# Conditioning (adaLN) projection at kernel start: first four blocks, product order, and start-up loads

A Trainium2 kernel in raw Bass, reviewed for correctness before it was run.

## The reference

~~~python
import jax, jax.numpy as jnp
from jax import lax
import numpy as np
D_MODEL = 1024
BATCH = 1
SEQ = 512
DEPTH = 1
DSA_HEADS = 8
DSA_HEAD_DIM = 64
DSA_WIDTH = DSA_HEADS * DSA_HEAD_DIM
IDX_HEADS = 8
IDX_DIM = 64
TOPK_MAX = 256
Q_BLOCK = 128
ROPE_THETA = 10000.0
GDN_HEADS = 8
GDN_DK = 64
GDN_DV = 64
GDN_QK_WIDTH = GDN_HEADS * GDN_DK
GDN_V_WIDTH = GDN_HEADS * GDN_DV
CONV_WIDTH = 4
CONV_CH = 2 * GDN_QK_WIDTH + GDN_V_WIDTH
CHUNK = 64
N_GROUPS = 4
EXPERTS_PER_GROUP = 4
N_EXPERTS = N_GROUPS * EXPERTS_PER_GROUP
TOP_K_IN_GROUP = 2
D_EXPERT = 256
NORM_EPS = 1e-6
SPLIT_SIZES = (DSA_WIDTH, DSA_WIDTH, DSA_WIDTH, IDX_HEADS * IDX_DIM, IDX_DIM, IDX_HEADS,
               GDN_QK_WIDTH, GDN_QK_WIDTH, GDN_V_WIDTH, GDN_V_WIDTH, GDN_HEADS, GDN_HEADS,
               D_MODEL, D_MODEL)
D_IN = sum(SPLIT_SIZES)
kernel_name = "hybrid_dsa_gdn_hmoe_block"
def rms_norm(x, w):
    xf = x.astype(jnp.float32)
    y = xf * lax.rsqrt(jnp.mean(xf * xf, axis=-1, keepdims=True) + NORM_EPS)
    return (y * w.astype(jnp.float32)).astype(x.dtype)
def l2_normalize(x):
    xf = x.astype(jnp.float32)
    return xf * lax.rsqrt(jnp.sum(xf * xf, axis=-1, keepdims=True) + NORM_EPS)
def rope_tables(positions, dim):
    inv_freq = ROPE_THETA ** (-jnp.arange(0, dim, 2, dtype=jnp.float32) / dim)
    ang = positions.astype(jnp.float32)[..., None] * inv_freq
    return jnp.cos(ang), jnp.sin(ang)
def apply_rope(x, cos, sin):
    x1, x2 = jnp.split(x.astype(jnp.float32), 2, axis=-1)
    return jnp.concatenate([x1 * cos - x2 * sin, x2 * cos + x1 * sin], axis=-1).astype(x.dtype)
def dsa_attention(q, k, v, qi, ki, wi, n_keep):
    B, S, H, Dh = q.shape
    nb = S // Q_BLOCK
    key_pos = jnp.arange(S)
    idx_scale = (IDX_HEADS * IDX_DIM) ** -0.5
    att_scale = Dh ** -0.5
    ki32 = ki.astype(jnp.float32)
    b_idx = jnp.arange(B)[:, None, None]
    def to_blocks(t):
        return t.reshape((B, nb, Q_BLOCK) + t.shape[2:]).swapaxes(0, 1)
    def block(args):
        q_b, qi_b, wi_b, start = args
        qpos = start + jnp.arange(Q_BLOCK)
        causal = key_pos[None, :] <= qpos[:, None]
        logits = jnp.einsum('bqhd,bsd->bqhs', qi_b.astype(jnp.float32), ki32)
        score = jnp.einsum('bqh,bqhs->bqs', wi_b.astype(jnp.float32), jax.nn.relu(logits)) * idx_scale
        score = jnp.where(causal[None], score, -jnp.inf)
        _, sel = lax.top_k(score, n_keep)
        k_sel = k[b_idx, sel].astype(jnp.float32)
        v_sel = v[b_idx, sel].astype(jnp.float32)
        valid = sel <= qpos[None, :, None]
        s = jnp.einsum('bqhd,bqkhd->bhqk', q_b.astype(jnp.float32), k_sel) * att_scale
        s = jnp.where(valid[:, None], s, -jnp.inf)
        p = jax.nn.softmax(s, axis=-1)
        o = jnp.einsum('bhqk,bqkhd->bqhd', p, v_sel)
        return o.astype(q.dtype)
    starts = jnp.arange(nb) * Q_BLOCK
    out = lax.map(block, (to_blocks(q), to_blocks(qi), to_blocks(wi), starts))
    return out.swapaxes(0, 1).reshape(B, S, H, Dh)
def causal_conv_silu(x, w):
    S = x.shape[1]
    xp = jnp.pad(x, ((0, 0), (CONV_WIDTH - 1, 0), (0, 0)))
    y = sum(xp[:, j:j + S] * w[j] for j in range(CONV_WIDTH))
    return jax.nn.silu(y)
def gated_delta_chunked(q, k, v, g, beta):
    B, S, H, dk = q.shape
    dv = v.shape[-1]
    N = S // CHUNK
    def chunks(t):
        t = jnp.moveaxis(t, 2, 1)
        t = t.reshape(t.shape[:2] + (N, CHUNK) + t.shape[3:])
        return jnp.moveaxis(t, 2, 0)
    q = chunks(q) * dk ** -0.5
    k, v, g, beta = chunks(k), chunks(v), chunks(g), chunks(beta)
    gc = jnp.cumsum(g, axis=-1)
    tri_incl = jnp.tril(jnp.ones((CHUNK, CHUNK), bool))
    tri_strict = jnp.tril(jnp.ones((CHUNK, CHUNK), bool), -1)
    diff = gc[..., :, None] - gc[..., None, :]
    decay = jnp.where(tri_incl, jnp.exp(jnp.where(tri_incl, diff, 0.0)), 0.0)
    kb = k * beta[..., None]
    vb = v * beta[..., None]
    lmat = jnp.where(tri_strict, jnp.einsum('nbhid,nbhjd->nbhij', kb, k) * decay, 0.0)
    a_mat = jnp.eye(CHUNK, dtype=jnp.float32) + lmat
    rhs = jnp.concatenate([vb, kb * jnp.exp(gc)[..., None]], axis=-1)
    sol = lax.linalg.triangular_solve(a_mat, rhs, left_side=True, lower=True, unit_diagonal=True)
    u, w = sol[..., :dv], sol[..., dv:]
    a_qk = jnp.einsum('nbhid,nbhjd->nbhij', q, k) * decay
    q_g = q * jnp.exp(gc)[..., None]
    k_dec = k * jnp.exp(gc[..., -1:] - gc)[..., None]
    g_last = jnp.exp(gc[..., -1])
    def step(state, xs):
        u_i, w_i, qg_i, aqk_i, kd_i, gl_i = xs
        v_new = u_i - jnp.einsum('bhck,bhkv->bhcv', w_i, state)
        o = jnp.einsum('bhck,bhkv->bhcv', qg_i, state) + jnp.einsum('bhij,bhjv->bhiv', aqk_i, v_new)
        state = state * gl_i[..., None, None] + jnp.einsum('bhck,bhcv->bhkv', kd_i, v_new)
        return state, o
    s0 = jnp.zeros((B, H, dk, dv), jnp.float32)
    _, o = lax.scan(step, s0, (u, w, q_g, a_qk, k_dec, g_last))
    o = jnp.moveaxis(o, 0, 2).reshape(B, H, S, dv)
    return jnp.moveaxis(o, 1, 2)
def hybrid_mixer(h, rope_a, rope_i, w_in, conv_w, a_log, dt_bias, gdn_norm,
                 w_branch_dsa, w_branch_gdn, w_out):
    B, S, _ = h.shape
    offsets = np.cumsum(SPLIT_SIZES)[:-1].tolist()
    (dq, dk_, dv_, iq, ik, iw, gq, gk, gv, gz, gb, ga, gate_a, gate_b) = jnp.split(h @ w_in, offsets, axis=-1)
    cos_a, sin_a = rope_a
    cos_i, sin_i = rope_i
    q = apply_rope(dq.reshape(B, S, DSA_HEADS, DSA_HEAD_DIM), cos_a[:, :, None], sin_a[:, :, None])
    k = apply_rope(dk_.reshape(B, S, DSA_HEADS, DSA_HEAD_DIM), cos_a[:, :, None], sin_a[:, :, None])
    v = dv_.reshape(B, S, DSA_HEADS, DSA_HEAD_DIM)
    qi = apply_rope(iq.reshape(B, S, IDX_HEADS, IDX_DIM), cos_i[:, :, None], sin_i[:, :, None])
    ki = apply_rope(ik, cos_i, sin_i)
    n_keep = min(TOPK_MAX, S // 4)
    y_a = dsa_attention(q, k, v, qi, ki, iw, n_keep).reshape(B, S, DSA_WIDTH)
    y_a = y_a @ w_branch_dsa
    qkv = causal_conv_silu(jnp.concatenate([gq, gk, gv], axis=-1), conv_w)
    cq, ck, cv = jnp.split(qkv, [GDN_QK_WIDTH, 2 * GDN_QK_WIDTH], axis=-1)
    qg = l2_normalize(cq.reshape(B, S, GDN_HEADS, GDN_DK))
    kg = l2_normalize(ck.reshape(B, S, GDN_HEADS, GDN_DK))
    vg = cv.reshape(B, S, GDN_HEADS, GDN_DV).astype(jnp.float32)
    beta = jax.nn.sigmoid(gb.astype(jnp.float32))
    g = -jnp.exp(a_log.astype(jnp.float32)) * jax.nn.softplus(ga.astype(jnp.float32) + dt_bias.astype(jnp.float32))
    o = gated_delta_chunked(qg, kg, vg, g, beta)
    z = gz.reshape(B, S, GDN_HEADS, GDN_DV).astype(jnp.float32)
    o = rms_norm(o, gdn_norm) * jax.nn.silu(z)
    y_b = o.reshape(B, S, GDN_V_WIDTH).astype(h.dtype) @ w_branch_gdn
    merged = jax.nn.sigmoid(gate_a) * y_a + jax.nn.sigmoid(gate_b) * y_b
    return merged @ w_out
def hierarchical_moe(h, w_rg, b_rg, w_re, b_re, w_eg, w_eu, w_ed):
    B, S, D = h.shape
    t = h.reshape(-1, D)
    grp_prob = jax.nn.softmax((t @ w_rg).astype(jnp.float32) + b_rg.astype(jnp.float32), axis=-1)
    g_w, g_id = lax.top_k(grp_prob, 1)
    e_logits = ((t @ w_re).astype(jnp.float32) + b_re.astype(jnp.float32)).reshape(-1, N_GROUPS, EXPERTS_PER_GROUP)
    in_grp = jnp.take_along_axis(e_logits, g_id[:, :, None], axis=1)[:, 0]
    e_prob = jax.nn.softmax(in_grp, axis=-1)
    e_w, e_local = lax.top_k(e_prob, TOP_K_IN_GROUP)
    e_w = e_w / jnp.sum(e_w, axis=-1, keepdims=True)
    e_id = g_id * EXPERTS_PER_GROUP + e_local
    gates = e_w * g_w
    dense_gate = jnp.sum(jax.nn.one_hot(e_id, N_EXPERTS, dtype=jnp.float32) * gates[..., None], axis=1)
    hg = jnp.einsum('td,edf->tef', t, w_eg)
    hu = jnp.einsum('td,edf->tef', t, w_eu)
    act = jax.nn.silu(hg) * hu * dense_gate[..., None].astype(t.dtype)
    y = jnp.einsum('tef,efd->td', act, w_ed)
    return y.reshape(B, S, D)
def setup_inputs(seed: int = 0) -> dict:
    key = jax.random.key(seed)
    ks = jax.random.split(key, 26)
    f32 = jnp.float32
    L, D = DEPTH, D_MODEL
    def nrm(k, shape, scale):
        return jax.random.normal(k, shape, f32) * scale
    dt = jax.random.uniform(ks[9], (L, GDN_HEADS), f32, 0.001, 0.1)
    return {
        "x": nrm(ks[0], (BATCH, SEQ, D), 1.0),
        "c": nrm(ks[1], (BATCH, D), 1.0),
        "positions": jnp.tile(jnp.arange(SEQ, dtype=jnp.int32)[None], (BATCH, 1)),
        "w_ada": nrm(ks[2], (L, D, 6 * D), 0.25 * D ** -0.5),
        "b_ada": nrm(ks[3], (L, 6 * D), 0.01),
        "mix_norm_pre": 1.0 + nrm(ks[4], (L, D), 0.02),
        "mix_norm_post": 1.0 + nrm(ks[5], (L, D), 0.02),
        "w_in": nrm(ks[6], (L, D, D_IN), D ** -0.5),
        "conv_w": nrm(ks[7], (L, CONV_WIDTH, CONV_CH), CONV_WIDTH ** -0.5),
        "a_log": jnp.log(jax.random.uniform(ks[8], (L, GDN_HEADS), f32, 1.0, 16.0)),
        "dt_bias": dt + jnp.log(-jnp.expm1(-dt)),
        "gdn_norm": 1.0 + nrm(ks[10], (L, GDN_DV), 0.02),
        "w_branch_dsa": nrm(ks[11], (L, DSA_WIDTH, D), DSA_WIDTH ** -0.5),
        "w_branch_gdn": nrm(ks[12], (L, GDN_V_WIDTH, D), GDN_V_WIDTH ** -0.5),
        "w_out": nrm(ks[13], (L, D, D), D ** -0.5),
        "ffn_norm_pre": 1.0 + nrm(ks[14], (L, D), 0.02),
        "ffn_norm_post": 1.0 + nrm(ks[15], (L, D), 0.02),
        "w_router_group": nrm(ks[16], (L, D, N_GROUPS), D ** -0.5),
        "b_router_group": nrm(ks[17], (L, N_GROUPS), 0.01),
        "w_router_expert": nrm(ks[18], (L, D, N_EXPERTS), D ** -0.5),
        "b_router_expert": nrm(ks[19], (L, N_EXPERTS), 0.01),
        "w_expert_gate": nrm(ks[20], (L, N_EXPERTS, D, D_EXPERT), D ** -0.5),
        "w_expert_up": nrm(ks[21], (L, N_EXPERTS, D, D_EXPERT), D ** -0.5),
        "w_expert_down": nrm(ks[22], (L, N_EXPERTS, D_EXPERT, D), D_EXPERT ** -0.5),
    }
def reference(x, c, positions, w_ada, b_ada, mix_norm_pre, mix_norm_post, w_in, conv_w, a_log,
              dt_bias, gdn_norm, w_branch_dsa, w_branch_gdn, w_out, ffn_norm_pre, ffn_norm_post,
              w_router_group, b_router_group, w_router_expert, b_router_expert,
              w_expert_gate, w_expert_up, w_expert_down):
    rope_a = rope_tables(positions, DSA_HEAD_DIM)
    rope_i = rope_tables(positions, IDX_DIM)
    c_act = jax.nn.silu(c)
    for l in range(DEPTH):
        mod = (c_act @ w_ada[l] + b_ada[l])[:, None, :]
        shift1, scale1, gate1, shift2, scale2, gate2 = jnp.split(mod, 6, axis=-1)
        h = rms_norm(x, mix_norm_pre[l]) * (1.0 + scale1) + shift1
        y = hybrid_mixer(h, rope_a, rope_i, w_in[l], conv_w[l], a_log[l], dt_bias[l], gdn_norm[l],
                         w_branch_dsa[l], w_branch_gdn[l], w_out[l])
        x = x + gate1 * rms_norm(y, mix_norm_post[l])
        h = rms_norm(x, ffn_norm_pre[l]) * (1.0 + scale2) + shift2
        y = hierarchical_moe(h, w_router_group[l], b_router_group[l], w_router_expert[l],
                             b_router_expert[l], w_expert_gate[l], w_expert_up[l], w_expert_down[l])
        x = (x + gate2 * rms_norm(y, ffn_norm_post[l])).astype(x.dtype)
    return x
_drawn_inputs = setup_inputs
def setup_inputs(seed=0):
    import zlib
    import numpy as np
    out = dict(_drawn_inputs(seed))
    spreads = {}
    factors = {'mix_norm_pre': 3.607,
     'mix_norm_post': 6.695,
     'gdn_norm': 6.878,
     'ffn_norm_post': 8.0,
     'b_router_group': 6.336,
     'b_router_expert': 7.885}
    for name, (base, spread) in spreads.items():
        noise = np.random.default_rng([zlib.crc32(name.encode()), seed]).standard_normal(out[name].shape)
        drawn = base * np.exp(spread * noise) if base else spread * noise
        out[name] = __import__('jax').numpy.asarray(drawn.astype(out[name].dtype))
    for name, factor in factors.items():
        out[name] = (out[name] * factor).astype(out[name].dtype)
    return out
~~~

## The kernel before

This version passed the check below.

Parts that the change does not touch are left out, as marked.

~~~python
from contextlib import ExitStack
import numpy as np
import concourse.bass as bass
from concourse import mybir
from concourse.alu_op_type import AluOpType as ALU
F32 = mybir.dt.float32
I32 = mybir.dt.int32
ACT = mybir.ActivationFunctionType
AX = mybir.AxisListType
P = 128
D, T = 1024, 512
KD, TB = D // P, T // P
H, DH = 8, 64
HW = H * DH
NKEEP = 128
NEG = -1e30
FAR = -3e38
EPS = 1e-6
NE, DE, NG, EG = 16, 256, 4, 4
BANKS = 8
TILES = 2 * T // P + NE - 1
LEVELS = 7
C_Q, C_K, C_V, C_IQ = 0, HW, 2 * HW, 3 * HW
C_IK = 4 * HW
C_IW = C_IK + DH
C_GQ = C_IW + H
C_Z = C_GQ + 3 * HW
C_B = C_Z + HW
C_GA = C_B + 2 * H
C_GB = C_GA + D
(M_ID, M_UPPER, M_HEADS, M_CAUSAL, M_LOWER, M_SWAP, M_LEVEL) = range(7)
N_SQ = M_LEVEL + LEVELS
(K_FREQ, K_SIGN, K_HALFPI, K_EPS, K_ONE, K_TIE) = range(6)
K_TOKEN = K_TIE + 4
K_ROW = K_TOKEN + TB
N_COL = K_ROW + 32
(R_C, R_PRE1, R_PRE2, R_CONV) = (0, KD, 2 * KD, 3 * KD)
N_ROWS = R_CONV + 4 * 12
def constants():
    i = np.arange(P)
    sq = np.zeros((P, N_SQ, P), np.float32)
    sq[:, M_ID] = np.eye(P)
    sq[:, M_UPPER] = i[:, None] <= i[None, :]
    sq[:, M_HEADS] = i[:, None] // DH == i[None, :] // DH
    sq[:, M_CAUSAL] = np.where(i[None, :] <= i[:, None], 0, NEG)
    sq[:, M_LOWER] = i[:, None] > i[None, :]
    sq[:, M_SWAP] = (i[:, None] ^ (DH // 2)) == i[None, :]
    for k in range(LEVELS):
        b = 1 << k
        same = i[:, None] // (2 * b) == i[None, :] // (2 * b)
        sq[:, M_LEVEL + k] = same & (i[:, None] % (2 * b) >= b) & (i[None, :] % (2 * b) < b)
    col = np.zeros((P, N_COL), np.float32)
    half = DH // 2
    freq = np.float32(10000.0) ** (-np.arange(0, DH, 2, dtype=np.float32) / np.float32(DH))
    col[:, K_FREQ] = freq[i % half]
    col[:, K_SIGN] = np.where(i % DH < half, -1, 1)
    col[:, K_HALFPI] = np.pi / 2
    col[:, K_EPS] = EPS
    col[:, K_ONE] = 1
    col[:, K_TIE:K_TIE + 4] = [4, 3, 2, 1]
    col[:, K_TOKEN:K_TOKEN + TB] = i[:, None] + P * np.arange(TB)
    col[:, K_ROW:] = np.arange(32)
    return sq.reshape(P, N_SQ * P), col
def rotated():
    return [("q", m) for m in range(4)] + [("k", m) for m in range(4)] + [("iq", m) for m in range(4)] + [("ik", 0)]
def attention(n, kind):
    m = n - {"s": 0, "pt": 1, "pv": 2}[kind]
    return [(kind, m // H, m % H)] if 0 <= m < TB * H else []
def plan_products():
    plan = [(("rows",), "v")]
    for n in range(4):
        plan += [(("ada", n), "a"), (("adac", n), "v")]
    plan += [(("h1", f), "va"[f % 2]) for f in range(KD)]
    seq = rotated()
    for n, it in enumerate(seq):
        plan.append((("rope",) + it, "a"))
        if n >= 1:
            plan.append((("swap",) + seq[n - 1], "v"))
        if it == ("k", 3):
            plan += [(("v", t), "a") for t in range(TB)]
    plan.append((("swap",) + seq[-1], "v"))
    plan.append((("small",), "v"))
    for m in range(12):
        plan.append((("conv", m), "a"))
        if m % 3 == 2:
            for n in (4 + 2 * (m // 3), 5 + 2 * (m // 3)):
                col = 6 <= n < 10
                plan.append((("ada", n), "a" if col else "v"))
                if col:
                    plan.append((("adac", n), "v"))
    plan += [(("z", t), "a") for t in range(TB)]
    for n in range(3 * H):
        plan.append((("idx", 1 + n // H, n % H), "a"))
        if n % 3 == 2:
            plan.append((("norm", n // 3), "a"))
    plan += [(("ktok", t), "a") for t in range(TB)] + [(("vtok", t), "a") for t in range(TB)]
    plan.append((("gc",), "v"))
    for c in range(TB):
        for g in range(2):
# ... lines 100 to 127 left out
def layer_kernel(nc, x, cond, positions, w_ada, b_ada, mix_pre, mix_post, w_in, conv_w, a_log, dt_bias, gdn_norm,
                 w_bd, w_bg, w_out, ffn_pre, ffn_post, w_rg, b_rg, w_re, b_re, w_eg, w_eu, w_ed, sq_c, col_c, out):
    PLAN = plan_products()
    ORDER = {name: n for n, (name, _) in enumerate(PLAN)}
# ... lines 132 to 135 left out
    with ExitStack() as ctx:
        def sb(name, shape, dt=F32):
            return ctx.enter_context(nc.sbuf_tensor(name, shape, dt))
        def sem(name):
            return ctx.enter_context(nc.semaphore(name))
        sq = sb("sq", [P, N_SQ, P])
        col = sb("col", [P, N_COL])
        rows = sb("rows", [N_ROWS, P])
# ... lines 144 to 152 left out
        X = sb("X", [P, TB, D])
        XN = sb("XN", [P, TB, D])
        HT = sb("HT", [P, KD, T])
        QKI = sb("QKI", [P, 12, T])
        KI = sb("KI", [P, T])
        V = sb("V", [P, TB, HW])
        C = sb("C", [P, 12, T])
        SZ = sb("SZ", [P, TB, HW])
        W = sb("W", [P, 3, KD, 512])
        AR = sb("AR", [P, 2, KD, 256])
        g1p = sb("g1p", [P, D])
        g2p = sb("g2p", [P, D])
        IS = sb("IS", [P, 1152])
        IW = sb("IW", [P, 1152])
        sc = sb("sc", [P, 16, 32])
        st = sb("st", [P, 40])
        S = sb("S", [P, 4, DH])
        small = sb("small", [P, TB, 24])
        ps = [ctx.enter_context(nc.psum_tensor(f"ps{n}", [P, 512], F32)) for n in range(BANKS)]
        ident = sq[:, M_ID, :]
        QT, KT, IQ = QKI[:, 0:4, :], QKI[:, 4:8, :], QKI[:, 8:12, :]
        cosT, sinT = SZ[:, 0, :], SZ[:, 1, :]
        ropeT = SZ[:, 2:4, :]
        KTOK = XN[:, 0:2, :].rearrange("p a (b n) -> p (a b) n", n=HW)
        VTOK = XN[:, 2:4, :].rearrange("p a (b n) -> p (a b) n", n=HW)
# ... lines 178 to 206 left out
        WBLOCKS = ["q", "k", "v", "iq", "small", "gq", "gk", "gv", "z",
                   "ga0", "gb0", "br0", "ga1", "gb1", "br1", "out0", "out1"]
        WAT = {n: i for i, n in enumerate(WBLOCKS)}
        NW_BLOCKS = len(WBLOCKS)
        WPARTS = {"small": 3, "br0": 2, "br1": 2}
        WREADY = {}
# ... lines 213 to 223 left out
        HALF = 3 * KD * 512 // 2
# ... lines 225 to 238 left out
        xs_d = nc.dram_tensor("xs_rows", (T, D), F32, kind="Internal").ap()
        place_d = nc.dram_tensor("place_token", (P * TILES, 1), I32, kind="Internal").ap()
        yd = nc.dram_tensor("place_rows", (P * TILES, D), F32, kind="Internal").ap()
# ... lines 242 to 255 left out
        GX = V[:, :, :].rearrange("p (s u) n -> p s (u n)", s=2)
        HX = [C[:, 2 * n:2 * n + 2, :].rearrange("p a (k n) -> p (a k) n", n=P) for n in range(2)]
        YT = [C[:, 4 + 2 * n:6 + 2 * n, :].rearrange("p a n -> p (a n)") for n in range(2)]
        SI = [C[:, 8, 256 * n:256 * n + 256] for n in range(2)]
        AC = [C[:, 9, 256 * n:256 * n + 256] for n in range(2)]
        ACT_T = [C[:, 10, 256 * n:256 * n + 256] for n in range(2)]
# ... lines 262 to 269 left out
        ada_sum = IW[:, 0:1024].rearrange("p (a n) -> p a n", n=512)
        cos_out = AR
        def gspace(g):
            base = Xf[:, g * 2048:(g + 1) * 2048]
# ... lines 274 to 281 left out
        G = [gspace(g) for g in range(2)]
# ... lines 283 to 288 left out
        OG = IQ
        OD = W[:, 2, 0:4, :]
        OAT, OGT = C[:, 4:8, :], C[:, 8:12, :]
        MT = QKI[:, 0:8, :]
        YS = XN
        Wa = W[:, 1].rearrange("p k n -> p (k n)")
        SM = [Wa[:, n * 512:(n + 1) * 512] for n in range(3)]
        PR = [Wa[:, (3 + n) * 512:(4 + n) * 512] for n in range(2)]
        PT = [Wa[:, (5 + n) * 512:(6 + n) * 512] for n in range(2)]
        AOFF = {1: 0, 2: 256, 3: 640}
        def scores(t, b):
            return t[:, AOFF[b]:AOFF[b] + P * (b + 1)]
        TODO = [(b, h) for b in range(TB) for h in range(H)]
        GSC = {n: sc[:, i, :] for i, n in enumerate(
            "beta g gc egc bgc nbgc t0 t1 t2 t3 osum orr wsc".split())}
        ssq, rstd = st[:, 0:4], st[:, 4:8]
        negm, rsum, rinv, rmax = st[:, 8:12], st[:, 12:16], st[:, 16:20], st[:, 20:24]
        block = ctx.enter_context(nc.Block())
        @block.sync
        def _(sp):
            def ada(n):
                for k in (2 * n, 2 * n + 1):
                    if k >= 2:
                        sp.wait_ge(ada_used, k - 1)
                    sp.dma_start(AR[:, k % 2], w_ada.rearrange("(k p) n -> p k n", p=P)[:, :, 256 * k:256 * k + 256])\
                      .then_inc(ada_in[k % 2], 16)
            def weights(name):
                i = WAT[name]
                if i >= 3:
                    sp.wait_ge(weights_used, i - 2)
                dst, done = wslot(name), weights_in[i % 3]
                if name == "small":
                    for at, c0, n in ((0, C_IK, DH), (DH, C_IK, DH), (2 * DH, C_IW, H), (2 * DH + H, C_B, 2 * H)):
                        sp.dma_start(dst[:, :, at:at + n], wcols(c0, n)).then_inc(done, 16)
                elif name.startswith("br"):
                    u = int(name[2]) * 512
                    for k, w in enumerate((w_bd, w_bg)):
                        sp.dma_start(dst[:, 4 * k:4 * k + 4, :], w.rearrange("(k p) n -> p k n", p=P)[:, :, u:u + 512])\
                          .then_inc(done, 16)
                elif name.startswith("out"):
                    u = int(name[3]) * 512
                    sp.dma_start(dst, w_out.rearrange("(k p) n -> p k n", p=P)[:, :, u:u + 512]).then_inc(done, 16)
                else:
                    at = {"q": C_Q, "k": C_K, "v": C_V, "iq": C_IQ, "gq": C_GQ, "gk": C_GQ + HW, "gv": C_GQ + 2 * HW,
                          "z": C_Z, "ga0": C_GA, "ga1": C_GA + 512, "gb0": C_GB, "gb1": C_GB + 512}[name]
                    sp.dma_start(dst, wcols(at)).then_inc(done, 16)
            sp.dma_start(X[:, 0:2, :], x[0:256, :].rearrange("(t p) d -> p t d", p=P)).then_inc(x_in, 16)
            sp.dma_start(X[:, 2:4, :], x[256:512, :].rearrange("(t p) d -> p t d", p=P)).then_inc(x_in, 16)
            for n in range(4):
                ada(n)
            for name in ("q", "k", "v"):
                weights(name)
            for before, name in (((), "iq"), ((), "small"), ((), "gq"), ((4, 5), "gk"), ((6, 7), "gv"), ((8, 9), "z")):
                for n in before:
                    ada(n)
                weights(name)
            ada(10)
            ada(11)
            for name in WBLOCKS[WAT["ga0"]:]:
                weights(name)
                if name == "ga0":
                    sp.wait_ge(product_done, ORDER[("ot", 0, 3)] + 1)
                if name == "ga1":
                    sp.wait_ge(s["dsa_set"], TB * H)
                    sp.dma_start(X[:, :, :], x.rearrange("(t p) d -> p t d", p=P)).then_inc(s["x_again"], 16)
            sp.wait_ge(s["xn_done"], 2 * TB)
            sp.dma_start(xs_d.rearrange("(t p) d -> p t d", p=P), XN[:, :, :]).then_inc(rows_stored, 16)
            sp.wait_ge(weights_used, NW_BLOCKS)
            sp.wait_ge(experts_set, 1)
            def expert_of(j):
                at = slice(j, j + 1) if isinstance(j, int) else bass.ds(j, 1)
                return sp.value_load(eid[0:1, at], min_val=0, max_val=NE - 1)
            def load_gate_up(j, slot):
                e = expert_of(j)
                wait_from(sp, gu_done, j - 1)
                for u, w in enumerate((w_eg, w_eu)):
                    sp.dma_start(expert_gu(slot)[:, :, u, :], w[bass.ds(e, 1)].rearrange("i (k p) f -> p (i k) f", p=P))\
                      .then_inc(gate_up_in[slot], 16)
            def load_down(j, slot):
                e = expert_of(j)
                wait_from(sp, down_done, j - 1)
                sp.dma_start(expert_d(slot), w_ed[bass.ds(e, 1)].rearrange("i (k p) n -> p (i k) n", p=P))\
                  .then_inc(down_in[slot], 16)
            def expert(j, slot):
                load_gate_up(j, slot)
                if not isinstance(j, int) or j >= 1:
                    load_down(j - 1, 1 - slot)
            steps(sp, expert)
            load_down(TILES - 1, (TILES - 1) % 2)
            for t in range(TB):
                sp.wait_ge(s["post_norm"], t + 1)
                sp.dma_start(out[t * P:(t + 1) * P, :], XN[:, t, :]).then_inc(s["out_done"], 16)
            sp.wait_ge(s["out_done"], 16 * TB)
        @block.gpsimd
        def _(pool):
# ... lines 384 to 388 left out
            pool.memset(ones[:, :], 1.0).then_inc(s["ones_set"], 1)
            pool.wait_ge(consts_in, 32)
            pool.wait_ge(s["trig_set"], 2)
            for n in range(13):
# ... lines 393 to 396 left out
            for c in range(TB):
                for g in range(2):
                    u = 2 * c + g
                    A = G[g]
# ... lines 401 to 419 left out
                    pool.tensor_tensor(heads(A["E1"]), heads(A["E1"]),
                                       sq[:, M_UPPER, :].unsqueeze(1).to_broadcast([P, 4, P]), ALU.mult)\
                        .then_inc(s["decay_masked"], 1)
                    link(pool.tensor_tensor(heads(A["E2"]), heads(A["E2"]),
                                            sq[:, M_LOWER, :].unsqueeze(1).to_broadcast([P, 4, P]), ALU.mult))
                    pool.tensor_tensor(heads(A["E2"]), heads(A["E2"]),
                                       scal("beta", c, g).unsqueeze(2).to_broadcast([P, 4, P]), ALU.mult)\
                        .then_inc(s["decay_masked"], 1)
                for g in range(2):
                    A = G[g]
                    pool.wait_ge(s["l_set"], 2 * c + g + 1)
                    link(pool.tensor_tensor(heads(A["LM"]), heads(A["E2"]),
                                            sq[:, M_LEVEL, :].unsqueeze(1).to_broadcast([P, 4, P]), ALU.mult))
                    pool.tensor_tensor(heads(A["XL"]), ident.unsqueeze(1).to_broadcast([P, 4, P]), heads(A["LM"]),
                                       ALU.subtract).then_inc(s["x0_set"], 1)
                for lv in range(1, LEVELS):
                    for g in range(2):
                        A = G[g]
# ... lines 438 to 441 left out
                        pool.tensor_tensor(heads(A["LM"]), heads(A["E2"]),
                                           sq[:, M_LEVEL + lv, :].unsqueeze(1).to_broadcast([P, 4, P]), ALU.mult)\
                            .then_inc(s["lm_set"], 1)
            pool.memset(order[:, :], 0).then_inc(zeros_set, 1)
# ... lines 446 to 464 left out
                    pool.wait_ge(out_scalar, k + 1)
                    pool.wait_ge(out_vector, k + 1)
                    pool.dma_start(yd.rearrange("(p j) d -> j p d", j=TILES)[k], YT[k % 2]).then_inc(tile_stored[k % 2], 16)
            pool.wait_ge(tile_stored[0], 16 * ((TILES + 1) // 2))
            pool.wait_ge(tile_stored[1], 16 * (TILES // 2))
            for t in range(TB):
                for k, dst in enumerate((Y1, Y2)):
                    n = k * TB + t
                    pool.indirect_dma_start(dst[:, t, :], None, yd,
                                            bass.IndirectOffsetOnAxis(address[:, n:n + 1], 0)).then_inc(both_in[t], 16)
        @block.scalar
        def _(act):
            done = [0]
            def link(ins):
                done[0] += 1
                ins.then_inc(scalar_step, 1)
                act.wait_ge(scalar_step, done[0])
            bc = lambda ap, n: ap.unsqueeze(0).to_broadcast([P, n])
            act.dma_start(rows[R_C:R_C + KD, :], cond.rearrange("(k n) -> k n", n=P)).then_inc(rows_in, 16)
            act.dma_start(rows[R_PRE1:R_PRE1 + KD, :], mix_pre.rearrange("(k n) -> k n", n=P)).then_inc(rows_in, 16)
            act.dma_start(rows[R_PRE2:R_PRE2 + KD, :], ffn_pre.rearrange("(k n) -> k n", n=P)).then_inc(rows_in, 16)
            act.dma_start(rows[R_CONV:N_ROWS, :], conv_w.rearrange("j (m n) -> (j m) n", n=P)).then_inc(rows_in, 16)
            act.dma_start(sq[:, :, :], sq_c.rearrange("p (a n) -> p a n", n=P)).then_inc(consts_in, 16)
            act.dma_start(col[:, :], col_c).then_inc(consts_in, 16)
            act.dma_start(HT[:, 0, :].bitcast(I32), bc(positions, T)).then_inc(pos_in, 16)
            act.dma_start(bada[:, :], b_ada.rearrange("(k n) -> k n", n=512)).then_inc(bias_in, 16)
            act.dma_start(small_in[:, 0:4], bc(b_rg, NG)).then_inc(small_sem, 16)
            act.dma_start(small_in[:, 4:20], bc(b_re, NE)).then_inc(small_sem, 16)
            act.dma_start(small_in[:, 20:84], bc(gdn_norm, DH)).then_inc(small_sem, 16)
            act.dma_start(small_in[:, 84:92], bc(a_log, H)).then_inc(small_sem, 16)
            act.dma_start(small_in[:, 92:100], bc(dt_bias, H)).then_inc(small_sem, 16)
            act.dma_start(wroute[:, :, 0:4], w_rg.rearrange("(k p) n -> p k n", p=P)).then_inc(small_sem, 16)
            act.dma_start(wroute[:, :, 4:20], w_re.rearrange("(k p) n -> p k n", p=P)).then_inc(small_sem, 16)
            act.wait_ge(vector_took, TURN[("rows",)][1])
            act.activation(ccol[:, :], cols[:, R_C:R_C + KD], ACT.Silu).then_inc(s["ccol_done"], 1)
            act.wait_ge(x_in, 32)
            for t in range(TB):
                act.activation(XN[:, t, :], X[:, t, :], ACT.Square, accum_out=ssq[:, t:t + 1]).then_inc(s["stats1"], 1)
            act.wait_ge(s["stats1"], TB)
            act.wait_ge(consts_in, 32)
            act.activation(rstd, ssq, ACT.Sqrt, bias=col[:, K_EPS:K_EPS + 1], scale=1.0 / D).then_inc(s["rms1"], 1)
            act.wait_ge(s["rstd1"], 1)
            for t in range(TB):
                act.activation(XN[:, t, :], X[:, t, :], ACT.Copy, scale=rstd[:, t:t + 1]).then_inc(s["xn_done"], 1)
            act.dma_start(g1p[:, :], bc(mix_post, D)).then_inc(post1_in, 16)
            act.dma_start(g2p[:, :], bc(ffn_post, D)).then_inc(post2_in, 16)
            act.wait_ge(s["angle_set"], 1)
            act.activation(sinT, HT[:, 1, :], ACT.Sin, scale=col[:, K_SIGN:K_SIGN + 1]).then_inc(s["trig_set"], 1)
            act.activation(cosT, HT[:, 2, :], ACT.Sin, scale=-1.0, bias=col[:, K_HALFPI:K_HALFPI + 1])\
                .then_inc(s["trig_set"], 1)
            def mod_row(n, k):
                product_ready(act, ("ada", n))
                if k >= 2:
                    m = [0, 1, 2, 3, 6, 7, 8, 9][k - 2]
                    act.wait_ge(product_done, ORDER[("adac", m)] + 1)
                ins = act.activation(modrow[0:1, k % 2, :], bank(("ada", n))[0:1, :], ACT.Copy)
                took(("ada", n), ins)
            for n in range(4):
                mod_row(n, n)
# ... lines 524 to 533 left out
            for n, it in enumerate(seq):
# ... lines 535 to 541 left out
                act.wait_ge(scalar_took, TURN[name][1])
                act.engine_nop().then_inc(s["raw_set"], 1) if False else act.sem_inc(s["raw_set"], 1)
                if it == ("k", 3):
                    for t in range(TB):
# ... lines 546 to 683 left out
            for t in range(TB):
# ... lines 685 to 694 left out
                act.wait_ge(s["xn2_done"], t + 1)
                act.activation(XN[:, t, :], X[:, t, :], ACT.Copy, scale=rstd[:, t:t + 1]).then_inc(s["xn_done"], 1)
            for f in range(1, KD, 2):
                name = ("h2", f)
# ... lines 699 to 734 left out
            for t in range(TB):
                act.wait_ge(s["y_sum"], t + 1)
                act.activation(scratch, Y1[:, t, :], ACT.Square, accum_out=ssq[:, t:t + 1]).then_inc(s["mse_done"], 1)
                act.wait_ge(s["mse_done"], t + 1)
                act.activation(rstd[:, t:t + 1], ssq[:, t:t + 1], ACT.Sqrt, bias=col[:, K_EPS:K_EPS + 1], scale=1.0 / D)\
                   .then_inc(s["mse_root"], 1)
        @block.vector
        def _(dve):
# ... lines 743 to 747 left out
            def own(name):
                dve.wait_ge(vector_took, TURN[name][1])
            product_ready(dve, ("rows",))
            took(("rows",), dve.tensor_copy(cols[:, :], bank(("rows",))[:, 0:N_ROWS]))
            dve.wait_ge(pos_in, 16)
            dve.wait_ge(consts_in, 32)
            h = [HT[:, n, :] for n in range(5)]
            link(dve.tensor_copy(h[3], h[0].bitcast(I32)))
            link(dve.tensor_scalar(h[3], h[3], col[:, K_FREQ:K_FREQ + 1], None, ALU.mult))
            big = 1.5 * 2.0 ** 23
            link(dve.tensor_scalar(h[4], h[3], 1.0 / (2 * np.pi), big, ALU.mult, ALU.add))
            link(dve.tensor_scalar(h[4], h[4], big, None, ALU.subtract))
            c1 = 6.28125
            c2 = float(np.float32(2 * np.pi - c1).view(np.uint32) & np.uint32(0xFFFFF000)) if False else 0.0019340515136718750
            c3 = 2 * np.pi - c1 - c2
            for k in (c1, c2, c3):
# ... lines 764 to 766 left out
            dve.scalar_tensor_tensor(h[2], h[1], -1.0, h[1], ALU.mult, ALU.max).then_inc(s["angle_set"], 1)
            def ada_sum_block(n):
                for u in range(2):
                    k = 2 * n + u
                    dve.wait_ge(ada_in[k % 2], 16 * (k // 2 + 1))
                    dst = ada_sum[:, n % 2, 256 * u:256 * u + 256]
                    for j in range(KD):
                        w = AR[:, k % 2, j, :]
                        if j == 0:
                            ins = dve.tensor_scalar(dst, w, ccol[:, 0:1], None, ALU.mult)
                        else:
                            ins = dve.scalar_tensor_tensor(dst, w, ccol[:, j:j + 1], dst, ALU.mult, ALU.add)
                        if j == KD - 1:
                            ins.then_inc(ada_used, 1)
                        else:
                            link(ins)
                dve.wait_ge(ada_used, 2 * n + 2)
                dve.sem_inc(s["ada_summed"], 1)
            def mod_cols(n):
                j = n if n < 4 else n - 2
                product_ready(dve, ("adac", n))
                took(("adac", n), dve.tensor_copy(mod[:, 4 * j:4 * j + 4], bank(("adac", n))[:, 0:4]))
            dve.wait_ge(s["ccol_done"], 1)
            for n in range(4):
                if n >= 2:
                    product_ready(dve, ("ada", n - 2))
                ada_sum_block(n)
                if n == 1:
                    dve.wait_ge(s["rms1"], 1)
                    dve.reciprocal(rstd, rstd).then_inc(s["rstd1"], 1)
                if n >= 1:
                    mod_cols(n - 1)
            mod_cols(3)
            own(("adac", 3))
            dve.scalar_tensor_tensor(acol[:, 0, :], mod[:, 8:16], 1.0, cols[:, R_PRE1:R_PRE1 + KD], ALU.add, ALU.mult)\
                .then_inc(s["acol_done"], 1)
            dve.wait_ge(s["acol_done"], 1)
            dve.wait_ge(s["trig_set"], 2)
            for f in range(0, KD, 2):
                name = ("h1", f)
                product_ready(dve, name)
                took(name, dve.tensor_scalar(HT[:, f, :], bank(name), acol[:, 0, f:f + 1], mod[:, f:f + 1],
                                             ALU.mult, ALU.add))
            dests = [QKI[:, n, :] for n in range(12)] + [KI[:, :]]
            for n, it in enumerate(rotated()):
                name = ("swap",) + it
                product_ready(dve, name)
                ins = dve.tensor_tensor(dests[n], bank(name), sinT, ALU.mult)
                took(name, ins)
                own(name)
                dve.wait_ge(s["cos_part"], n + 1)
# ... lines 818 to 826 left out
            for m in range(12):
                dve.wait_ge(scalar_took, TURN[("conv", m)][1])
                r = conv_raw(m)
                for j in range(4):
                    w = cols[:, R_CONV + 12 * j + m:R_CONV + 12 * j + m + 1]
                    if j == 0:
                        ins = dve.tensor_scalar(C[:, m, :], r[:, 0:T], w, None, ALU.mult)
# ... lines 834 to 836 left out
                if m % 3 == 0:
                    for n in (4 + 2 * (m // 3), 5 + 2 * (m // 3)):
                        product_ready(dve, ("ada", n - 2))
                        ada_sum_block(n)
                if m % 3 == 2:
                    for n in (4 + 2 * (m // 3), 5 + 2 * (m // 3)):
                        if 6 <= n < 10:
                            mod_cols(n)
                            continue
                        product_ready(dve, ("ada", n))
                        dst = (g1p if n < 6 else g2p)[:, (n % 2) * 512:(n % 2) * 512 + 512]
                        dve.wait_ge(post1_in if n < 6 else post2_in, 16)
                        took(("ada", n), dve.tensor_tensor(dst, bank(("ada", n)), dst, ALU.mult))
            own(("adac", 9))
            link(dve.scalar_tensor_tensor(acol[:, 1, :], mod[:, 24:32], 1.0, cols[:, R_PRE2:R_PRE2 + KD],
                                          ALU.add, ALU.mult))
            t3 = lambda n: GSC[n].rearrange("p (t h) -> p t h", h=H)
# ... lines 854 to 885 left out
            link(dve.tensor_scalar(GSC["beta"], GSC["beta"], 1.0, None, ALU.add))
            dve.reciprocal(GSC["beta"], GSC["beta"]).then_inc(s["beg_set"], 1)
            dve.wait_ge(s["gate_ln"], 1)
            link(dve.scalar_tensor_tensor(GSC["t3"], GSC["t3"], 0.0, GSC["t2"], ALU.max, ALU.add))
# ... lines 890 to 1019 left out
            for t in range(TB):
# ... lines 1021 to 1030 left out
                dve.wait_ge(s["mse_root"], t + 1)
                dve.reciprocal(rstd[:, t:t + 1], rstd[:, t:t + 1]).then_inc(s["xn2_done"], 1)
            for f in range(0, KD, 2):
                name = ("h2", f)
# ... lines 1035 to 1037 left out
            RL = IS[:, 0:80].rearrange("p (t n) -> p t n", n=20)
            R = IS[:, 128:1024].rearrange("p (a t n) -> p a t n", t=TB, n=16)
# ... lines 1040 to 1115 left out
            for n, o in enumerate((o1, o2)):
                link(dve.tensor_tensor(over, o, pos, ALU.mult))
                link(dve.tensor_reduce(fad[:, TB * n:TB * n + TB], over, AX.X, ALU.add))
            dve.tensor_copy(token[:, :], col[:, K_TOKEN:K_TOKEN + TB]).then_inc(address_set, 1)
            dve.tensor_copy(address[:, :], fad).then_inc(address_set, 1)
            def evacuate_h(j, slot):
# ... lines 1122 to 1147 left out
            for t in range(TB):
                dve.wait_ge(s["mse_root"], TB + t + 1)
                link(dve.reciprocal(rstd[:, t:t + 1], rstd[:, t:t + 1]))
                link(dve.scalar_tensor_tensor(Y1[:, t, :], Y1[:, t, :], rstd[:, t:t + 1], g2p[:, :], ALU.mult, ALU.mult))
                dve.tensor_tensor(XN[:, t, :], X[:, t, :], Y1[:, t, :], ALU.add).then_inc(s["post_norm"], 1)
        @block.tensor
        def _(pe):
            at = [0]
            def begin(name):
                n = at[0]
                assert PLAN[n][0] == name, (PLAN[n], name)
                if n >= BANKS:
                    who, turn = TURN[PLAN[n - BANKS][0]]
                    pe.wait_ge(vector_took if who == "v" else scalar_took, turn)
                return ps[n % BANKS]
            def end(ins):
                ins.then_inc(product_done, 1)
                at[0] += 1
            def mm(o, a, b, first=True, last=True):
                return pe.matmul(o, a, b, start=first, stop=last)
            def taken(name):
                who, turn = TURN[name]
                pe.wait_ge(vector_took if who == "v" else scalar_took, turn)
            def four_transposes(name, src):
                b = begin(name)
                for k in range(4):
                    ins = pe.transpose(b[:, k * P:(k + 1) * P], src(k), ident)
                end(ins)
            def ada(n, k):
                b = begin(("ada", n))
                pe.wait_ge(s["ada_summed"], n + 1)
                mm(b[:, :], ones[:, :], ada_sum[:, n % 2, :], True, False)
                end(mm(b[:, :], sq[0:12, M_ID, n:n + 1].to_broadcast([12, P]), bada[:, :], False, True))
            def adac(n, k):
                b = begin(("adac", n))
                taken(("ada", n))
                for j in range(4):
                    ins = mm(b[:, j:j + 1], modrow[0:1, k % 2, j * P:(j + 1) * P], ones[0:1, 0:1])
                end(ins)
            def features(name, w, m):
                b = begin(name)
                for k in range(KD):
                    ins = mm(b[:, :], w[:, k, m * P:(m + 1) * P], HT[:, k, :], k == 0, k == KD - 1)
                end(ins)
            def tokens(name, w, t):
                b = begin(name)
                for k in range(KD):
                    ins = mm(b[:, :], HT[:, k, t * P:(t + 1) * P], w[:, k, :], k == 0, k == KD - 1)
                end(ins)
            def used():
                pe.wait_ge(product_done, at[0])
                pe.sem_inc(weights_used, 1)
            pe.wait_ge(rows_in, 64)
            pe.wait_ge(consts_in, 32)
            b = begin(("rows",))
            end(pe.transpose(b[:, 0:N_ROWS], rows[:, :], sq[0:N_ROWS, M_ID, 0:N_ROWS]))
            pe.wait_ge(s["ones_set"], 1)
            pe.wait_ge(bias_in, 16)
            for n in range(4):
                ada(n, n)
                adac(n, n)
            pe.wait_ge(s["xn_done"], TB)
            for f in range(KD):
                four_transposes(("h1", f), lambda t: XN[:, t, f * P:(f + 1) * P])
            taken(("h1", KD - 1))
            taken(("h1", KD - 2))
            seq = rotated()
            def swap(n):
                b = begin(("swap",) + seq[n])
                pe.wait_ge(s["raw_set"], n + 1)
                end(mm(b[:, :], sq[:, M_SWAP, :], raw[:, n % 2, :]))
            for n, it in enumerate(seq):
                kind, m = it
                wname = {"q": "q", "k": "k", "iq": "iq", "ik": "small"}[kind]
                if m == 0:
                    weights_ready(pe, wname)
                features(("rope",) + it, wslot(wname), m)
                if n >= 1:
                    swap(n - 1)
# ... lines 1227 to 1233 left out
            swap(12)
            b = begin(("small",))
            for t in range(TB):
                for k in range(KD):
                    ins = mm(b[:, 32 * t:32 * t + 24], HT[:, k, t * P:(t + 1) * P], wslot("small")[:, k, 128:152],
                             k == 0, k == KD - 1)
            end(ins)
            used()
            k = 4
            for m in range(12):
# ... lines 1244 to 1249 left out
                if m % 3 == 2:
                    for n in (4 + 2 * (m // 3), 5 + 2 * (m // 3)):
                        ada(n, k)
                        if 6 <= n < 10:
                            adac(n, k)
                            k += 1
            weights_ready(pe, "z")
# ... lines 1257 to 1260 left out
            for n in range(3 * H):
                qb, h = 1 + n // H, n % H
                b = begin(("idx", qb, h))
                rw = slice(64 * (h % 2), 64 * (h % 2) + 64)
                w = P * (qb + 1)
                end(mm(b[:, 0:w], IQ[rw, h // 2, qb * P:(qb + 1) * P], KI[rw, 0:w]))
                if n % 3 == 2:
                    m = n // 3
                    b = begin(("norm", m))
                    pe.wait_ge(s["square_set"], m + 1)
                    end(mm(b[:, :], sq[:, M_HEADS, :], Xf[:, 1024 + (m % 2) * 512:1536 + (m % 2) * 512]))
            pe.wait_ge(s["normed"], 8)
            for t in range(TB):
# ... lines 1274 to 1301 left out
            for c in range(TB):
# ... lines 1303 to 1314 left out
                for lv in range(LEVELS):
                    if lv > 0:
                        for g in range(2):
                            A = G[g]
# ... lines 1319 to 1323 left out
                    if lv > 0:
                        for g in range(2):
                            A = G[g]
# ... lines 1327 to 1331 left out
                    for g in range(2):
                        A = G[g]
# ... lines 1334 to 1338 left out
                for g in range(2):
                    A = G[g]
# ... lines 1341 to 1480 left out
_INS = ['x', 'c', 'positions', 'w_ada', 'b_ada', 'mix_norm_pre', 'mix_norm_post', 'w_in', 'conv_w', 'a_log', 'dt_bias',
        'gdn_norm', 'w_branch_dsa', 'w_branch_gdn', 'w_out', 'ffn_norm_pre', 'ffn_norm_post', 'w_router_group',
        'b_router_group', 'w_router_expert', 'b_router_expert', 'w_expert_gate', 'w_expert_up', 'w_expert_down']
def kernel(**inputs):
# ... lines 1485 to 1490 left out
    for name in _INS:
        a = _np.ascontiguousarray(_np.asarray(inputs[name])[0])
        arrays[f"in_{name}"] = a
        args.append(nc.dram_tensor(f"in_{name}", a.shape, _mybir.dt.from_np(a.dtype), kind="ExternalInput").ap())
    for name, a in zip(("squares", "columns"), constants()):
        arrays[name] = a
        args.append(nc.dram_tensor(name, a.shape, _mybir.dt.float32, kind="ExternalInput").ap())
    out = nc.dram_tensor("out", (T, D), _mybir.dt.float32, kind="ExternalOutput").ap()
# ... lines 1499 to 1502 left out
~~~

## The change

The first four 512-wide blocks of the conditioning projection move from the vector engine to the tensor engine. Each is a row product of `ccol` with the streamed `w_ada` slices, and the bias is added in the same accumulation. The small constant loads move to the head of the sync queue, and the loads of `x` are interleaved with the first `w_ada` slices. The product plan issues each `ada` row one step ahead of the matching `adac` transposition, so the tensor engine need not wait for the scalar copy straight away. The later blocks keep the vector path.

~~~diff
--- before.py
+++ after.py
@@ -67,10 +67,13 @@
     m = n - {"s": 0, "pt": 1, "pv": 2}[kind]
     return [(kind, m // H, m % H)] if 0 <= m < TB * H else []
 def plan_products():
     plan = [(("rows",), "v")]
-    for n in range(4):
-        plan += [(("ada", n), "a"), (("adac", n), "v")]
+    for n in range(5):
+        if n < 4:
+            plan.append((("ada", n), "a"))
+        if n >= 1:
+            plan.append((("adac", n - 1), "v"))
     plan += [(("h1", f), "va"[f % 2]) for f in range(KD)]
     seq = rotated()
     for n, it in enumerate(seq):
         plan.append((("rope",) + it, "a"))
@@ -331,11 +334,19 @@
                 else:
                     at = {"q": C_Q, "k": C_K, "v": C_V, "iq": C_IQ, "gq": C_GQ, "gk": C_GQ + HW, "gv": C_GQ + 2 * HW,
                           "z": C_Z, "ga0": C_GA, "ga1": C_GA + 512, "gb0": C_GB, "gb1": C_GB + 512}[name]
                     sp.dma_start(dst, wcols(at)).then_inc(done, 16)
+            sp.dma_start(rows[R_C:R_C + KD, :], cond.rearrange("(k n) -> k n", n=P)).then_inc(rows_in, 16)
+            sp.dma_start(rows[R_PRE1:R_PRE1 + KD, :], mix_pre.rearrange("(k n) -> k n", n=P)).then_inc(rows_in, 16)
+            sp.dma_start(rows[R_PRE2:R_PRE2 + KD, :], ffn_pre.rearrange("(k n) -> k n", n=P)).then_inc(rows_in, 16)
+            sp.dma_start(rows[R_CONV:N_ROWS, :], conv_w.rearrange("j (m n) -> (j m) n", n=P)).then_inc(rows_in, 16)
+            sp.dma_start(sq[:, :, :], sq_c.rearrange("p (a n) -> p a n", n=P)).then_inc(consts_in, 16)
+            sp.dma_start(col[:, :], col_c).then_inc(consts_in, 16)
+            ada(0)
             sp.dma_start(X[:, 0:2, :], x[0:256, :].rearrange("(t p) d -> p t d", p=P)).then_inc(x_in, 16)
+            ada(1)
             sp.dma_start(X[:, 2:4, :], x[256:512, :].rearrange("(t p) d -> p t d", p=P)).then_inc(x_in, 16)
-            for n in range(4):
+            for n in range(2, 4):
                 ada(n)
             for name in ("q", "k", "v"):
                 weights(name)
             for before, name in (((), "iq"), ((), "small"), ((), "gq"), ((4, 5), "gk"), ((6, 7), "gv"), ((8, 9), "z")):
@@ -479,14 +490,8 @@
                 done[0] += 1
                 ins.then_inc(scalar_step, 1)
                 act.wait_ge(scalar_step, done[0])
             bc = lambda ap, n: ap.unsqueeze(0).to_broadcast([P, n])
-            act.dma_start(rows[R_C:R_C + KD, :], cond.rearrange("(k n) -> k n", n=P)).then_inc(rows_in, 16)
-            act.dma_start(rows[R_PRE1:R_PRE1 + KD, :], mix_pre.rearrange("(k n) -> k n", n=P)).then_inc(rows_in, 16)
-            act.dma_start(rows[R_PRE2:R_PRE2 + KD, :], ffn_pre.rearrange("(k n) -> k n", n=P)).then_inc(rows_in, 16)
-            act.dma_start(rows[R_CONV:N_ROWS, :], conv_w.rearrange("j (m n) -> (j m) n", n=P)).then_inc(rows_in, 16)
-            act.dma_start(sq[:, :, :], sq_c.rearrange("p (a n) -> p a n", n=P)).then_inc(consts_in, 16)
-            act.dma_start(col[:, :], col_c).then_inc(consts_in, 16)
             act.dma_start(HT[:, 0, :].bitcast(I32), bc(positions, T)).then_inc(pos_in, 16)
             act.dma_start(bada[:, :], b_ada.rearrange("(k n) -> k n", n=512)).then_inc(bias_in, 16)
             act.dma_start(small_in[:, 0:4], bc(b_rg, NG)).then_inc(small_sem, 16)
             act.dma_start(small_in[:, 4:20], bc(b_re, NE)).then_inc(small_sem, 16)
@@ -785,19 +790,12 @@
             def mod_cols(n):
                 j = n if n < 4 else n - 2
                 product_ready(dve, ("adac", n))
                 took(("adac", n), dve.tensor_copy(mod[:, 4 * j:4 * j + 4], bank(("adac", n))[:, 0:4]))
-            dve.wait_ge(s["ccol_done"], 1)
+            dve.wait_ge(s["rms1"], 1)
+            dve.reciprocal(rstd, rstd).then_inc(s["rstd1"], 1)
             for n in range(4):
-                if n >= 2:
-                    product_ready(dve, ("ada", n - 2))
-                ada_sum_block(n)
-                if n == 1:
-                    dve.wait_ge(s["rms1"], 1)
-                    dve.reciprocal(rstd, rstd).then_inc(s["rstd1"], 1)
-                if n >= 1:
-                    mod_cols(n - 1)
-            mod_cols(3)
+                mod_cols(n)
             own(("adac", 3))
             dve.scalar_tensor_tensor(acol[:, 0, :], mod[:, 8:16], 1.0, cols[:, R_PRE1:R_PRE1 + KD], ALU.add, ALU.mult)\
                 .then_inc(s["acol_done"], 1)
             dve.wait_ge(s["acol_done"], 1)
@@ -1172,11 +1170,22 @@
                 b = begin(name)
                 for k in range(4):
                     ins = pe.transpose(b[:, k * P:(k + 1) * P], src(k), ident)
                 end(ins)
+            def ada_row(n):
+                b = begin(("ada", n))
+                for u in range(2):
+                    k = 2 * n + u
+                    pe.wait_ge(ada_in[k % 2], 16 * (k // 2 + 1))
+                    for j in range(KD):
+                        ins = mm(b[0:1, 256 * u:256 * u + 256], ccol[:, j:j + 1], AR[:, k % 2, j, :], j == 0, False)
+                    ins.then_inc(ada_used, 1)
+                    ins = mm(b[0:1, 256 * u:256 * u + 256], sq[0:12, M_ID, n:n + 1],
+                             bada[:, 256 * u:256 * u + 256], False, True)
+                end(ins)
             def ada(n, k):
                 b = begin(("ada", n))
-                pe.wait_ge(s["ada_summed"], n + 1)
+                pe.wait_ge(s["ada_summed"], n - 3)
                 mm(b[:, :], ones[:, :], ada_sum[:, n % 2, :], True, False)
                 end(mm(b[:, :], sq[0:12, M_ID, n:n + 1].to_broadcast([12, P]), bada[:, :], False, True))
             def adac(n, k):
                 b = begin(("adac", n))
@@ -1202,11 +1211,14 @@
             b = begin(("rows",))
             end(pe.transpose(b[:, 0:N_ROWS], rows[:, :], sq[0:N_ROWS, M_ID, 0:N_ROWS]))
             pe.wait_ge(s["ones_set"], 1)
             pe.wait_ge(bias_in, 16)
-            for n in range(4):
-                ada(n, n)
-                adac(n, n)
+            pe.wait_ge(s["ccol_done"], 1)
+            for n in range(5):
+                if n < 4:
+                    ada_row(n)
+                if n >= 1:
+                    adac(n - 1, n - 1)
             pe.wait_ge(s["xn_done"], TB)
             for f in range(KD):
                 four_transposes(("h1", f), lambda t: XN[:, t, f * P:(f + 1) * P])
             taken(("h1", KD - 1))
~~~

## The check

The check is the build for the chip, then a run in the instruction-level simulator with its race detector on. The run must end, and the outputs must be finite and agree with the reference within bounds. The ways it can end:

A. it passes
B. a data race: two accesses to the same memory (SBUF, PSUM or DRAM) that nothing orders, a PSUM bank conflict among them
C. a semaphore race: a wait that different increments can meet, or an increment or clear that is not ordered with a wait and can change what the wait sees
D. deadlock or hang: instructions wait on each other for ever, whether the build finds the cycle, the simulator stops, or the run times out
E. NaN or inf turns up in an output or on the way
F. wrong values: finite, but they differ from the reference by more than the check allows
G. a read of memory that was never written or still holds another tile's data, or an access out of bounds
H. the build refuses the kernel: no space, an operand or instruction that the hardware rules do not allow, or a check of the builder such as low-precision accumulation
I. the chip stops the program with an error

## The review, before the run

**Product order.** The plan now gives rows 0, ada0 1, ada1 2, adac0 3, ada2 4, adac1 5, ada3 6, adac2 7, adac3 8, then h1 at 9 to 16. The tensor loop `for n in range(5)` issues exactly that, so the assert in `begin` holds. There are still eight products here, so every later bank index is unchanged. Scalar takes ada0..3 and vector takes rows, adac0..3, both in plan order. adac3 reuses bank 0 after rows is taken. h1 f=0 reuses bank 1 after ada0 is taken.

**Deadlock.**
- `ada(1)` on sync waits for `ada_used` 1 and 2, and both come from `ada_row(0)`. That needs rows, `ones_set`, `bias_in` and `ccol_done`, none of which needs X, so the second half of X is issued.
- `ada(2)` waits for 3 and 4, from `ada_row(1)`, which precedes `adac(0)`.
- `ada(3)` waits for 5 and 6, from `ada_row(2)`, which follows `adac(0)` and so needs scalar's `mod_row(0)`. That needs `rstd1` and `angle_set`. Vector posts `angle_set` first and `rstd1` right after `rms1`, and X is already on its way.
- `mod_row(2)` waits for adac0 (product 3) and `mod_row(3)` for adac1 (product 5). Each precedes the ada product it accompanies. No cycle.

**AR and its semaphores.** The DMA of slice k waits for `ada_used` >= k-1, which means slice k-2 has been consumed. The increment sits on the j=7 matmul. Matmuls complete in order, and the `product_done` scheme already relies on that. Tensor waits `16 * (k // 2 + 1)`: 16 for k=0,1, up to 64 for k=6,7. Vector continues at 80 for k=8. Two loads on one `ada_in` semaphore are never in flight together.

**`ada_used` from two engines.** Tensor posts 1 to 8 and vector posts 9 to 24. Vector reaches block 4 only after `mod_cols(3)` has waited for adac3, which follows all eight tensor increments. Its wait of 2n+2 = 10 at n=4 is 8+2. No wait can be met by a different set.

**`ada_summed`.** It now counts only blocks 4 to 11, and `n - 3` gives 1 to 8.

**`ccol`.** Tensor waits for `ccol_done`. Vector lost its own wait, but it reads `ccol` only from block 4 on. By then it is ordered behind the write through adac3 and tensor's wait.

**PSUM accumulation: least trusted.** Two halves share one bank. The u=1 `start` clears the written bits of the whole bank in quadrant 0, columns 0 to 255 included. By then the first half has had all eight products and its bias matmul with stop, and nothing adds to it again. Clearing bits leaves data, as the Trainium skill's page on PSUM states. `adac` already puts four `start` matmuls into one bank. Within u=1, j=0 overwrites and sets the bits, and j=1..7 and the bias add. Only row 0 is written. The sole reader, `mod_row`, takes `bank(("ada", n))[0:1, :]`, so the unwritten rows 1 to 127 are never read. The bank's next user overwrites them.

**Shapes and layout.** Stationary [128,1] against moving [128,256] gives [1,256]. `ccol[p,j]` is silu(c) at 128j+p, and `AR[p,j,:]` is the same row of `w_ada`. The bias is one-hot [12,1] against `bada` [12,256], which selects row n at columns 256u. A one-column fp32 stationary operand is legal as far as the shown code and pages say.

**`ada_sum` in IW.** First written at block 4 by the j=0 `tensor_scalar`, so nothing stale is read.

**Moved loads.** `rows_in` still reaches 64 and `consts_in` 32. Every visible first consumer waits on these semaphores, none on queue order.

**rstd and acol.** The reciprocal still sits between `rms1` and `rstd1`. `own(("adac", 3))` covers `mod` and `cols`.

**Numerics.** The same fp32 sum in another order. A flip in top-k or routing is possible but very unlikely.

A 0.89, B 0.03, C 0.02, D 0.02, E 0.005, F 0.015, G 0.005, H 0.01, I 0.005.

Forecast: A.

## The result

The version passed the check.

## Which parts matter

Each of these was run through the same check:

- the change without its part at lines 335 to 337 (from `sp.dma_start(X[:, 0:2, :], x[0:256, :].rearrange("(t p) d -> p t d", p`) of the kernel before: deadlocked ("DeadlockException: Deadlock detected! / simulate(): machine quiescent with 15 timeline(s) still parked — deadlock: /   core 0 I-1972: parked on SemWait { wait: SyncWait { sync_type: semaphore, id: 113, ant_name: Some("product_done"), wait_mode: sem_ge_imm, wait_value: Some(1), wait_reg: None }, receive_overhead_ns: 7 }")
- the change without its part at lines 483 to 488 (from `act.dma_start(rows[R_C:R_C + KD, :], cond.rearrange("(k n) -> k n", n=`) of the kernel before: failed with a data race ("RaceCondition: Single-core race (core 0) / WRITE(rows) without proper synchronization with prior op WRITE(rows) that updates rows_in to 16, but this WRITE only waited on rows_in >= 0. Both are SDMA packets (numbered per (queue, engine) ring, over the whole run, in the order their producers registered them): prior is packets on HWDGE queue of SP (qSPDynamicHW) engines 0,1,2,3,4,5,6,7 (#0 on engine 0); current is packets on HWDGE queue of Activation (qActDynamicHW) engines 0,1,2,3,4,5,6,7 (#0 on engine 0): different DMA queues, and nothing but a waited sem")
- the change without its part at lines 789 to 799 (from `dve.wait_ge(s["ccol_done"], 1)`) of the kernel before: failed with a semaphore race ("SemaphoreRace: SP (I-62) waits for semaphore $120 ada_used >= 1, which can be met by PE (I-4076) (incremented it to 1) and also by DVE (I-2014) (incremented it to 3): on hardware the wait may pass after either.")

## Why

The change holds because its hand-overs were made complete, and the three runs with a part left out show what happens when two of them, the start-up loads and `ada_used`, are not.

**Start-up loads.** Tensor begins with `pe.wait_ge(rows_in, 64)`. The four loads that raise `rows_in`, and the two that raise `consts_in`, now stand only at the head of the sync queue.
- Without the sync part at lines 335 to 337, neither queue issues them. Tensor stands at `rows_in` 64, ahead of its first product. Vector stands at its first product wait, `product_ready(dve, ("rows",))`. Vector waits for tensor, and tensor waits for a count that nobody raises. The run ended in a deadlock with a timeline parked on `product_done` with `wait_value: Some(1)`. The tool text does not name its engine, but only the rows product stands first in the plan.
- Without the removal at lines 483 to 488, both queues write `rows`. The run reported a data race between the SP and Activation queues.

**`ada_used`.** Tensor now raises it to 8 with `ins.then_inc(ada_used, 1)`, and vector takes over from 9. What orders the two is `mod_cols(3)`. It waits for the ("adac", 3) product, the ninth, and tensor issues that product after all eight increments. Vector reaches `ada_sum_block(4)` only later in its own order. With the old vector loop kept (lines 789 to 799), both engines count blocks 0 to 3. The detector then reported that SP's wait for `ada_used >= 1` "can be met by PE (I-4076) (incremented it to 1) and also by DVE (I-2014) (incremented it to 3)". So the shared counter rests here on that order between the two engines.

**`ada_summed`.** It now starts at block 4, and `pe.wait_ge(s["ada_summed"], n - 3)` starts at 1. Had `n + 1` stayed, tensor at `ada(4)` would wait for 5. Vector, after summing blocks 4 and 5, stands at `product_ready(dve, ("ada", 4))` with the count at 2. Each would wait for the other (not run).

**The shared PSUM bank.** `ada_row` finishes the first half, its bias matmul included, before the second half's `j == 0` start. That start clears the written bits of the whole bank in the quadrant but leaves the data, as the Trainium skill's page on PSUM says. One bias matmul over all 512 columns after both halves would overwrite columns 0 to 255 with the bias alone (not run).

**Unwritten PSUM rows.** `ada_row` writes row 0 only, and `mod_row` reads only `bank(("ada", n))[0:1, :]`. Blocks 4, 5, 10 and 11 are read by vector over all partitions, so they need a product that writes all of them, as the old `ada` with `ones` does. Using `ada_row` there would have vector read rows 1 to 127, which that product does not write (not run).

**`AR` slots.** Sync waits for `ada_used >= k - 1` before it reloads a slot. That count is reached when the last operation that reads slice k-2 completes: a tensor matmul for slices 0 to 7, a vector operation from slice 8 on.

**Product order.** `plan_products` and the tensor loop use the same `range(5)` pattern, and the assert in `begin` checks them against each other at build time. There are still nine products up to ("adac", 3), so later bank indices do not move.

The evidence does not settle whether the new row order or the interleaving of `X` with `w_ada` matters. No run isolates them from the rest, and no timing is shown.

## On a chip

The pass shows that the order and the values hold in the simulator's model; it shows nothing of speed, and the reordering of loads and products was not timed on a chip. That a second `start` in a bank leaves the finished half's data in place is measured on trn2 according to the Trainium skill's page on PSUM. That this particular program runs on a chip rests on nothing shown.

## The review in hindsight

The forecast was right. One step that the runs bear out is the `ada_used` count: "Tensor posts 1 to 8 and vector posts 9 to 24. Vector reaches block 4 only after `mod_cols(3)` has waited for adac3". The run with the old vector loop kept failed on this very semaphore, so this was a hand-over to prove.

The check that `rows_in` "still reaches 64" and `consts_in` 32 was also to the point. The two runs that broke the move of the loads gave a deadlock and a data race.

The review named the two halves in one PSUM bank as the place of least trust. Its argument there is sound: the first half is complete, bias included, before the second start. The passing run went through that place, but no run with a part left out isolates it, while two of the three failing runs lay in the moved loads, to which it gave two sentences. The trace of sync, tensor, scalar and vector for a cycle used real counts and holds.

## What to carry to other kernels

When loads move from one queue to another, check that each is issued exactly once: with none the waiting engine hung here, and with two the writes raced. When one counter passes from one engine to another, find the wait that puts the last increment of the first before the first increment of the second. Kept duplicate work on the old engine turned into a semaphore race here. Where two accumulation groups in disjoint columns share a PSUM bank and quadrant and each begins with a start, check that the first is finished, bias included, before the second starts, since the start clears the bank's written bits in that quadrant.
